# A change to a kernel

A Trainium2 kernel in Tile for eight cores. Each change is traced through the code before it is run; then its result is given, and at the end why.

## The inputs

From the reference program:

~~~python
D_MODEL = 1024
BATCH = 1
SEQ = 256
DEPTH = 2
HEAD_DIM = 64
RET_HEADS = 4
RET_DIM = RET_HEADS * HEAD_DIM
SSD_HEADS = 8
SSD_HEAD_DIM = 64
SSD_INNER = SSD_HEADS * SSD_HEAD_DIM
SSD_GROUPS = 2
SSD_STATE = 64
SSD_CONV = 4
SSD_CONV_DIM = SSD_INNER + 2 * SSD_GROUPS * SSD_STATE
SB_HEADS = 4
SB_DIM = SB_HEADS * HEAD_DIM
D_MIX = RET_DIM + SSD_INNER + SB_DIM
IN_SPLITS = (RET_DIM, RET_DIM, RET_DIM, RET_DIM, SSD_INNER, SSD_CONV_DIM, SSD_HEADS, SB_DIM, SB_DIM, SB_DIM)
D_IN = 4 * RET_DIM + SSD_INNER + SSD_CONV_DIM + SSD_HEADS + 3 * SB_DIM
CHUNK = 128
Q_BLOCK = 128
D_FF = 3584
N_EXPERTS = 8
TOP_K = 2
ROPE_BASE = 10000.0
EPS = 1e-6
N_DENSE = (DEPTH + 1) // 2
N_MOE = DEPTH // 2
kernel_name = 'hybrid_retention_ssd_stickbreaking_moe'
_drawn_inputs = setup_float32
def setup_float32(seed: int = 0) -> dict:
    key = jax.random.key(0)
    ks = jax.random.split(key, 20)
    f32 = jnp.float32
    nrm = lambda k, shape, fan: jax.random.normal(k, shape, f32) * (fan ** -0.5)
    gain = lambda k, shape: 1.0 + 0.02 * jax.random.normal(k, shape, f32)
    dt = jnp.exp(jax.random.uniform(ks[6], (DEPTH, SSD_HEADS), f32) * (math.log(0.1) - math.log(0.001)) + math.log(0.001))
    return {
        'x': jax.random.normal(ks[0], (BATCH, SEQ, D_MODEL), f32),
        'norm1_w': gain(ks[1], (DEPTH, D_MODEL)),
        'w_in': nrm(ks[2], (DEPTH, D_MODEL, D_IN), D_MODEL),
        'ret_norm_w': gain(ks[3], (DEPTH, RET_DIM)),
        'ssd_conv_w': nrm(ks[4], (DEPTH, SSD_CONV, SSD_CONV_DIM), SSD_CONV),
        'ssd_conv_b': 0.01 * jax.random.normal(ks[5], (DEPTH, SSD_CONV_DIM), f32),
        'ssd_dt_bias': dt + jnp.log(-jnp.expm1(-dt)),
        'ssd_a_log': jnp.log(jax.random.uniform(ks[7], (DEPTH, SSD_HEADS), f32, 1.0, 16.0)),
        'ssd_d': gain(ks[8], (DEPTH, SSD_HEADS)),
        'ssd_norm_w': gain(ks[9], (DEPTH, SSD_INNER)),
        'w_out': nrm(ks[10], (DEPTH, D_MIX, D_MODEL), D_MIX),
        'norm2_w': gain(ks[11], (DEPTH, D_MODEL)),
        'ffn_w_gate': nrm(ks[12], (N_DENSE, D_MODEL, D_FF), D_MODEL),
        'ffn_w_up': nrm(ks[13], (N_DENSE, D_MODEL, D_FF), D_MODEL),
        'ffn_w_down': nrm(ks[14], (N_DENSE, D_FF, D_MODEL), D_FF),
        'moe_router': nrm(ks[15], (N_MOE, D_MODEL, N_EXPERTS), D_MODEL),
        'moe_w_gate': nrm(ks[16], (N_MOE, N_EXPERTS, D_MODEL, D_FF), D_MODEL),
        'moe_w_up': nrm(ks[17], (N_MOE, N_EXPERTS, D_MODEL, D_FF), D_MODEL),
        'moe_w_down': nrm(ks[18], (N_MOE, N_EXPERTS, D_FF, D_MODEL), D_FF),
        'final_norm_w': gain(ks[19], (D_MODEL,)),
    }
def setup_float32(seed=0):
    import zlib
    import numpy as np
    out = dict(_drawn_inputs(seed))
    spreads = {}
    factors = {'ret_norm_w': 3.046, 'ssd_conv_b': 3.13, 'ssd_d': 3.156, 'final_norm_w': 2.837}
    for name, (base, spread) in spreads.items():
        noise = np.random.default_rng([zlib.crc32(name.encode()), seed]).standard_normal(out[name].shape)
        drawn = base * np.exp(spread * noise) if base else spread * noise
        out[name] = jnp.asarray(drawn.astype(out[name].dtype))
    for name, factor in factors.items():
        out[name] = (out[name] * factor).astype(out[name].dtype)
    return out
def setup_inputs():
    return {k: jnp.asarray(v).astype(jnp.bfloat16) for k, v in setup_float32(0).items()}
~~~

## The kernel

This version passes the check below. Parts that the changes do not touch are left out, as marked.

~~~python
import ml_dtypes
import numpy as np
import concourse.bass as bass
from concourse import mybir
AF = mybir.ActivationFunctionType
OP = mybir.AluOpType
AX = mybir.AxisListType
BF = mybir.dt.bfloat16
F32 = mybir.dt.float32
I32 = mybir.dt.int32
EIGHT = ("core_a", "core_b", "hbm")
EPS = 1e-6
NEG = -1e30
CAP = 128
NBUF = 14
EXPLN = "natural_log_exp_and_others"
SILU = "silu_and_others"
def input_shard_spec():
    return {
        "norm2_w": (None, EIGHT),
        "ret_norm_w": (None, ("core_a", "core_b")),
        "ssd_dt_bias": (None, EIGHT),
# ... lines 23 to 44 left out
    ident = np.eye(128, dtype=np.float32)
# ... lines 46 to 67 left out
def kernel(tc, ins, outs):
# ... lines 69 to 71 left out
    NB = bt_np.shape[2]
# ... lines 73 to 77 left out
    blk = pid % 2
    grp = pid // 4
    with tc.sbuf_pool(name="cst", bufs=1) as cst, tc.sbuf_pool(name="wbig", bufs=1) as wb, \
            tc.sbuf_pool(name="wk", bufs=1) as wk, tc.psum_pool(name="ps", bufs=1) as pp:
        TAGS = {"A": 4, "B": 2, "C": 1, "W": 1}
        cyc = [0]
        def ps(cols=512, dt=F32, tag=None):
            if tag is None:
                tag = "AAAABBC"[cyc[0] % 7]
                cyc[0] += 1
            return pp.tile([128, cols], dt, name="ps" + tag, tag=tag, bufs=TAGS[tag])
        def wt(shape, dt, name, tag=None, bufs=1):
            return wk.tile(shape, dt, name=name, tag=tag or name, bufs=bufs)
        def cs(shape, dt, name, tag=None):
            return cst.tile(shape, dt, name=name, tag=tag or name, bufs=1)
        def PRE(name):
            tc.keep_in_program_order(nc.scalar.preload_act_table_set(name))
# ... lines 95 to 100 left out
        bt = cs([128, NB], BF, "bt")
        nc.scalar.dma_start(out=bt[:], in_=bt_d[bass.ds(pid, 1)].rearrange("o p f -> p (o f)"))
        PRE(EXPLN)
        w_in = ins["w_in"]
        WD = [[], []]
        def load_win(l):
            src = w_in[l].rearrange("(k p) e -> p k e", p=128)
            wa = wb.tile([128, 2, 8, 256], BF, name=f"wa_{l}", tag="wbuf", bufs=NBUF)
            wc = wb.tile([128, 4096], BF, name=f"wc_{l}", tag="wbuf", bufs=NBUF)
# ... lines 110 to 114 left out
            def ld(dst, src_):
                rec(e.dma_start(out=dst, in_=src_))
            ld(wv[:, :, 128:129], src[:, :, bass.ds(2304 + pid, 1)])
            ld(wv[:, :, 0:64], src[:, :, bass.ds(512 + 64 * hq, 64)])
            ld(wv[:, :, 64:128], src[:, :, bass.ds(2824 + 64 * hq, 64)])
            ld(w1[:, :, 192:256], src[:, :, bass.ds(1536 + 64 * pid, 64)])
            ld(w1[:, :, 128:192], src[:, :, bass.ds(2176 + 64 * grp, 64)])
            ld(w1[:, :, 0:64], src[:, :, bass.ds(2048 + 64 * grp, 64)])
            ld(w1[:, :, 64:128], src[:, :, bass.ds(1024 + 64 * pid, 64)])
            ld(wqk[:, :, 128:192], src[:, :, bass.ds(256 + 64 * hq, 64)])
            ld(wqk[:, :, 0:64], src[:, :, bass.ds(64 * hq, 64)])
            ld(w7[:, :, 64:128], src[:, :, bass.ds(2312 + 64 * hq, 64)])
            ld(w7[:, :, 128:192], src[:, :, bass.ds(2568 + 64 * hq, 64)])
            ld(w7[:, :, 0:64], src[:, :, bass.ds(768 + 64 * hq, 64)])
            for a in (0, 128):
                nc.gpsimd.tensor_copy(wqk[:, :, a + 64:a + 96], wqk[:, :, a + 32:a + 64])
# ... lines 131 to 134 left out
        cvw, cvb = ins["ssd_conv_w"], ins["ssd_conv_b"]
        for (c0, r0, off) in ((64, 23, 64 * pid), (0, 23, 640 + 64 * grp), (0, 13, 512 + 64 * grp)):
            nc.gpsimd.dma_start(out=st_[r0:r0 + 8, c0:c0 + 64], in_=cvw[:, :, bass.ds(off, 64)].rearrange("l k c -> (l k) c"))
            nc.gpsimd.dma_start(out=st_[r0 + 8:r0 + 10, c0:c0 + 64], in_=cvb[:, bass.ds(off, 64)])
        sc_b = cs([128, 3, 2], BF, "sc_b")
        for k, nm in enumerate(("ssd_dt_bias", "ssd_a_log", "ssd_d")):
            nc.gpsimd.dma_start(out=sc_b[:, k, :], in_=ins[nm][:, :].rearrange("l o -> (l o)").partition_broadcast(128))
        W = [load_win(0)]
        ftb = cs([128, 512], F32, "ftb")
        nc.scalar.dma_start(out=ftb[:], in_=ft_d[bass.ds(pid, 1)].rearrange("o p f -> p (o f)"))
        dec, trig = ftb[:, 0:256], ftb[:, 256:512]
        identb = idb[:]
# ... lines 147 to 150 left out
        nc.vector.tensor_copy(f4[:], bt[:, 0:512])
        ident, kkm, triu, negtri = f4[:, 0:128], f4[:, 128:256], f4[:, 256:384], f4[:, 384:512]
        iota = cs([128, 128], F32, "iota")
        nc.gpsimd.tensor_copy(iota[:], iotab)
# ... lines 155 to 170 left out
        def load_wout(l):
            wo = cs([128, 8, 128], BF, f"wo_{l}")
            s = ins["w_out"][l]
            nc.sync.dma_start(out=wo[64:128, :, :], in_=s[256:768, :].rearrange("(r p) d -> p r d", p=64))
            nc.sync.dma_start(out=wo[0:64, 0:4, :], in_=s[0:256, :].rearrange("(r p) d -> p r d", p=64))
            nc.sync.dma_start(out=wo[0:64, 4:8, :], in_=s[768:1024, :].rearrange("(r p) d -> p r d", p=64))
            return wo
        def load_gu(tag, src, cols):
            t = wb.tile([128, 8, 512], BF, name=tag, tag="wbuf", bufs=NBUF)
            s = src.rearrange("(k p) f -> p k f", p=128)
            for hf in range(2):
                PF.append(nc.sync.dma_start(out=t[:, 4 * hf:4 * hf + 4, 0:cols], in_=s[:, 4 * hf:4 * hf + 4, 0:cols]))
            return t
        def load_dn(src, rows):
            t = wb.tile([128, 4, 1024], BF, name="wd", tag="wbuf", bufs=NBUF)
            nf = rows // 128
            for hf in range(2):
                a, b = 2 * hf, min(2 * hf + 2, nf)
                if b > a:
                    PF.append(nc.sync.dma_start(out=t[:, a:b, :], in_=src[a * 128:b * 128, :].rearrange("(f p) d -> p f d", p=128)))
            if rows % 128:
                PF.append(nc.sync.dma_start(out=t[0:rows % 128, nf, :], in_=src[nf * 128:rows, :]))
            return t
# ... lines 194 to 196 left out
        nc.sync.dma_start(out=stl[1:3, :], in_=ins["norm2_w"][:, :])
        nc.sync.dma_start(out=stl[0:1, :], in_=ins["norm1_w"][1:2, bass.ds(128 * pid, 128)])
        WO = [load_wout(0)]
        PF = []
        FG = load_gu("wg", ins["ffn_w_gate"][0], 448)
        nc.sync.dma_start(out=FG[:, :, 448:512], in_=ins["ffn_w_up"][0].rearrange("(k p) f -> p k f", p=128)[:, :, 384:448])
        FU = load_gu("wu", ins["ffn_w_up"][0], 384)
        FD0 = len(PF)
        FD = load_dn(ins["ffn_w_down"][0], 448)
        FD1 = len(PF)
        WO.append(load_wout(1))
        MG, MU, MD = [], [], []
# ... lines 209 to 221 left out
        SYNC = mybir.DependencyInfo(mybir.DependencyClass.Sync, mybir.DependencyReason.DATA)
        nxt = [FD1]
        def gate(dmas, ins_):
            for d in dmas:
                tc.add_manual_dep(d.ins, ins_.ins.name, SYNC, reason="load window")
        def window(n, ins_):
            gate(PF[nxt[0]:nxt[0] + n], ins_)
            nxt[0] += n
        pw = ps(tag="W")
        wmt = cs([128, 512], BF, "wmt")
        nc.vector.memset(wmt[:], 0.0)
        def warm(n):
            for _ in range(n):
                i = nc.tensor.matmul(pw[:, 0:512], lhsT=identb, rhs=wmt[:], start=True, stop=True)
                tc.keep_in_program_order(i)
        def pow_rstd(out, in_):
            nc.scalar.activation(out, in_, AF.Ln, bias=epsb[0:out.shape[0], :])
            nc.scalar.activation(out, out, AF.Exp, scale=-0.5)
        def bcast(rstd, n, tag, ptag=None):
            p = ps(tag=ptag)
            for i in range(n):
                nc.tensor.matmul(p[:, i * 128:(i + 1) * 128], lhsT=rstd[:, i:i + 1].to_broadcast([128, 128]),
                                 rhs=ident, start=True, stop=True)
            sb = wt([128, n * 128], F32, tag)
            nc.scalar.copy(sb[:], p[:, 0:n * 128])
            return sb
        def sigm(e, x):
            nc.scalar.activation(e, x, AF.Exp, scale=-1.0)
            nc.scalar.activation(e, e, AF.Ln, bias=1.0)
            nc.scalar.activation(e, e, AF.Exp, scale=-1.0)
# ... lines 252 to 257 left out
        xn_ = [0]
        def exchange(out_t, in_t, a2a=False):
            kw = {"rearrange": "R p S f -> S p R f"} if a2a else {"repeat": "R p f -> S p R f"}
            xn_[0] += 1
            with tc.collective(replica_groups=G8, shared_outs=[out_t], sems=1, stream=f"x{xn_[0]}") as cc:
                (r,) = cc.sems
                inc = cc.remote_dma_broadcast_einops(out_t, in_t, remote_sem=r, **kw)
                cc.wait_inc(r, inc, acquire=[out_t])
        def stats(gat, c0, n):
            v = gat[:, :, c0:c0 + 4].bitcast(F32)
            ss = wt([128, 2], F32, f"ss{n}")
            nc.vector.tensor_reduce(out=ss[:], in_=v.rearrange("p r b -> p b r"), op=OP.add, axis=AX.X)
            rs = wt([128, 2], F32, f"rs{n}")
            pow_rstd(rs[:], ss[:])
            return rs
        def ssq_pay(sq, scale_col, lo, hi, dst, ptag=None):
            p = ps(tag=ptag)
            for b in range(2):
                nc.tensor.matmul(p[:, b:b + 1], lhsT=sq[lo:hi, b * 128:(b + 1) * 128], rhs=scale_col[lo:hi, :], start=True, stop=True)
            return nc.vector.tensor_copy(dst, p[:, 0:2])
        warm(6)
        rs0 = wt([128, 2], F32, "rs0")
        ms0 = wt([128, 2], F32, "ms0")
        junk = wt([128, 1024], BF, "junk", "J2")
        for b in range(2):
            nc.scalar.activation(junk[:], xtok[:, b, :], AF.Square, scale=1.0 / 32, accum_out=ms0[:, b:b + 1])
        pow_rstd(rs0[:], ms0[:])
        pn1 = ps(1024, BF)
        nc.tensor.transpose(pn1[:, 0:8], stn[:, :], identb[0:8, 0:8])
        n1f = cs([128, 8], F32, "n1f")
        nc.vector.tensor_copy(n1f[:], pn1[:, 0:8])
        xT0 = wt([128, 8, 260], BF, "xT0", "E2")
        for k in range(8):
            p = ps(1024, BF)
# ... lines 292 to 294 left out
        pprm = ps(1024, BF)
        nc.tensor.transpose(pprm[:, 0:64], st_[:, :], identb[0:64, 0:64])
        prm = cs([128, 64], F32, "prm")
        nc.vector.tensor_copy(prm[:], pprm[:, 0:64])
        prl = cs([128, 5], F32, "prl")
        n1o, n2o, hw = prl[:, 0:1], prl[:, 1:3], prl[:, 3:5]
        sc = cs([128, 3, 2], F32, "sc")
        nc.vector.tensor_copy(sc[:], sc_b[:])
        aneg = cs([128, 2], F32, "aneg")
        nc.scalar.activation(aneg[:], sc[:, 1, :], AF.Exp)
        nc.vector.tensor_scalar(out=aneg[:], in0=aneg[:], scalar1=-1.0, scalar2=None, op0=OP.mult)
        dg1, dg2, dgd = [], [], []
        def diags(l, e):
            d2 = cs([128, 4, 128], BF, f"dg2_{l}")
            d1 = cs([64, 4, 64], BF, f"dg1_{l}")
            dd = cs([128, 64], BF, f"dgd_{l}")
            for k in range(4):
                e.tensor_scalar(out=d2[:, k, :], in0=identb, scalar1=prm[:, 23 + 4 * l + k:24 + 4 * l + k], scalar2=None, op0=OP.mult)
            for k in range(4):
                e.tensor_scalar(out=d1[:, k, :], in0=identb[0:64, 0:64], scalar1=prm[0:64, 13 + 4 * l + k:14 + 4 * l + k], scalar2=None, op0=OP.mult)
            e.tensor_scalar(out=dd[64:128, :], in0=identb[64:128, 64:128], scalar1=sc[64:128, 2, l:l + 1], scalar2=None, op0=OP.mult)
            dg1.append(d1)
            dg2.append(d2)
            dgd.append(dd)
        diags(0, nc.vector)
        ncb1 = cs([128, 2, 2], F32, "ncb1")
        nc.vector.tensor_scalar(out=ncb1[:, 0, :], in0=prm[:, 21:23], scalar1=-1.0, scalar2=None, op0=OP.mult)
        nc.vector.tensor_scalar(out=ncb1[:, 1, :], in0=prm[:, 31:33], scalar1=-1.0, scalar2=None, op0=OP.mult)
        xres = wt([128, 256], F32, "xres")
        p = ps(1024, BF)
        for b in range(2):
            nc.tensor.transpose(p[:, b * 128:(b + 1) * 128], xtok[:, b, bass.ds(128 * pid, 128)], identb)
        nc.scalar.copy(xres[:], p[:, 0:256])
        def mixer(l, xT, rs, xres):
            w1, wqk, wv, w7 = W[l]
            V, A, T, G = nc.vector, nc.scalar, nc.tensor, nc.gpsimd
            mm = dict(skip_group_check=True)
            def proj(wt_, c0, m=128, lo=0, tag=None):
                p = ps(tag=tag)
                for k in range(8):
                    T.matmul(p[lo:lo + m, 0:256], lhsT=wt_[:, k, c0:c0 + m], rhs=xT[:, k, 0:256], start=(k == 0), stop=(k == 7))
                return p
            def proj_own(wt_, c0, tag=None):
                p = ps(tag=tag)
                for k in range(8):
                    T.matmul(p[:, 0:128], lhsT=wt_[:, k, c0:c0 + 128], rhs=xT[:, k, bass.ds(128 * blk, 128)], start=(k == 0), stop=(k == 7))
                return p
            s2, s1 = S2[l], S1[l]
            zr = wt([128, 256], F32, "zr")
            dtr = wt([128, 2], F32, "dtr")
            dtm = wt([128, 2], F32, "dtm")
            dt_ = wt([128, 2], F32, "dt_")
            a_ = wt([128, 2], F32, "a_")
            vm = wt([128, 2], F32, "vm")
            vc = wt([128, 2, 64], F32, "vc")
            bv = wt([128, 2, 64], BF, "bv")
            ah = wt([128, 2, 2], BF, "ah")
            nacs = wt([128, 3], F32, "nacs")
            lt = wt([128, 384], F32, "lt")
            trb = wt([128, 256], F32, "trb")
            kb = wt([128, 256], F32, "kb")
            qa = wt([128, 128], F32, "qa")
            kk = wt([128, 256], F32, "kk")
            st = wt([128, 256], F32, "st")
            e2 = wt([128, 256], F32, "e2")
            e1 = wt([64, 256], F32, "e1")
            ez = wt([128, 256], F32, "ez")
            cx = wt([128, 256], BF, "cx")
            bs = wt([64, 256], BF, "bs")
            xdt = wt([128, 2, 64], BF, "xdt")
            mt = wt([128, 384], BF, "mt")
            gy = wt([128, 256], F32, "gy")
            sqs = wt([128, 256], BF, "sqs")
            qb = wt([128, 128], BF, "qb")
            kbb = wt([128, 256], BF, "kbb")
            gr = wt([64, 128], F32, "gr")
            gw = wt([64, 128], F32, "gw")
            zm = wt([128, 256], F32, "zm")
            zc = wt([128, 256], F32, "zc")
            sp = wt([128, 256], F32, "sp")
            ww = wt([128, 256], BF, "ww")
            sqr = wt([64, 128], F32, "sqr")
            rr = wt([64, 128], F32, "rr")
            pay32 = wt([128, 130], F32, "pay")
            pay = pay32[:].bitcast(BF)
            b2, b1 = prm[:, 31 + l:32 + l], prm[0:64, 21 + l:22 + l]
            with tc.manual_schedule(engines={mybir.EngineType.PE, mybir.EngineType.DVE, mybir.EngineType.Activation}):
                pv = ps(tag="A")
                for b in range(2):
                    for k in range(8):
                        T.matmul(pv[:, b * 129:(b + 1) * 129], lhsT=xT[:, k, b * 128:(b + 1) * 128], rhs=wv[:, k, :], start=(k == 0), stop=(k == 7))
                pvv = pv[:, 0:258].rearrange("p (b c) -> p b c", b=2)
                V.tensor_tensor(out=dtr[:], in0=pvv[:, :, 128], in1=rs[:], op=OP.mult)
                V.tensor_scalar(out=dtr[:], in0=dtr[:], scalar1=sc[:, 0, l:l + 1], scalar2=None, op0=OP.add)
                V.scalar_tensor_tensor(out=dtm[:], in0=dtr[:], scalar=-1.0, in1=dtr[:], op0=OP.mult, op1=OP.min)
                A.activation(dtm[:], dtm[:], AF.Exp)
                A.activation(dtm[:], dtm[:], AF.Ln, bias=1.0)
                V.tensor_reduce(out=vm[:], in_=pvv[:, :, 0:64], op=OP.add, axis=AX.X)
                V.tensor_scalar(out=vm[:], in0=vm[:], scalar1=1.0 / 64, scalar2=None, op0=OP.mult)
                g2 = proj(w1, 128, tag="A")
                V.scalar_tensor_tensor(out=dt_[:], in0=dtr[:], scalar=0.0, in1=dtm[:], op0=OP.max, op1=OP.add)
                V.tensor_scalar(out=a_[:], in0=dt_[:], scalar1=aneg[:, l:l + 1], scalar2=None, op0=OP.mult)
                V.tensor_copy(ah[:, 0, :], a_[:])
# ... lines 398 to 404 left out
                pa = ps(tag="B")
                T.matmul(pa[:, 0:128], lhsT=identb, rhs=lnegb, start=True, stop=False, **mm)
                T.matmul(pa[:, 256:384], lhsT=identb, rhs=lnegb, start=False, stop=False, **mm)
                for q in range(2):
                    T.matmul(pa[:, 0:128], lhsT=ah[:, q, 0:1].to_broadcast([128, 128]), rhs=triub, start=False, stop=(q == 1), **mm)
                    T.matmul(pa[:, 128:384], lhsT=ah[:, q, 1:2].to_broadcast([128, 128]), rhs=triu2b, start=False, stop=(q == 1), **mm)
                    T.matmul(pa[:, 384:386], lhsT=triub, rhs=ah[:, q, :], start=False, stop=(q == 1), **mm)
                    T.matmul(pa[:, 386:387], lhsT=lowb, rhs=ah[:, q, 0:1], start=False, stop=(q == 1), **mm)
                V.tensor_tensor(out=s1[:, 3:259], in0=g1[0:64, 0:256], in1=rb[0:64, :], op=OP.mult)
                V.tensor_tensor(out=zr[64:128, :], in0=g1[64:128, 0:256], in1=rb[64:128, :], op=OP.mult)
# ... lines 415 to 432 left out
                A.activation(lt[:, 256:384], pa[:, 256:384], AF.Exp, bias=nacs[:, 1:2])
                V.scalar_tensor_tensor(out=qb[64:128, :], in0=g7[64:128, 0:128], scalar=0.125, in1=rb[64:128, bass.ds(128 * blk, 128)], op0=OP.mult, op1=OP.mult)
                V.tensor_tensor(out=gr[:], in0=g7[0:64, 0:128], in1=rb[0:64, bass.ds(128 * blk, 128)], op=OP.mult)
                g8 = proj(w7, 128, 64, 64, tag="A")
                V.tensor_tensor(out=kbb[64:128, :], in0=g8[64:128, 0:256], in1=rb[64:128, :], op=OP.mult)
                g5 = proj(wqk, 128, tag="A")
                V.scalar_tensor_tensor(out=cx[:], in0=pc2[:, 0:256], scalar=b2, in1=e2[:], op0=OP.add, op1=OP.mult)
                V.scalar_tensor_tensor(out=bs[:], in0=pc2[0:64, 256:512], scalar=b1, in1=e1[:], op0=OP.add, op1=OP.mult)
                pz = ps(tag="C")
                for b in range(2):
                    c_ = slice(b * 128, (b + 1) * 128)
                    T.matmul(pz[:, c_], lhsT=identb, rhs=sbm[:, c_], start=(b == 0), stop=False, **mm)
                    T.matmul(pz[:, c_], lhsT=kbb[64:128, c_], rhs=qb[64:128, :], start=False, stop=True, **mm)
                A.copy(zc[:], pz[:, 0:256])
                V.tensor_tensor(out=kb[:], in0=g5[:, 0:256], in1=trb[:], op=OP.mult)
                g3 = proj_own(wqk, 0, tag="A")
# ... lines 449 to 457 left out
                pk = ps(tag="A")
                T.matmul(pk[:, 0:256], lhsT=kkm, rhs=kb[:], start=True, stop=True)
                V.tensor_tensor(out=qa[:], in0=g3[:, 0:128], in1=trb[:, bass.ds(128 * blk, 128)], op=OP.mult)
                A.activation(zm[:], zm[:], AF.Exp)
                A.activation(ez[64:128, :], ez[64:128, :], AF.Ln, bias=1.0)
                A.copy(kk[:], pk[:, 0:256])
                A.activation(zm[:], zm[:], AF.Ln, bias=1.0)
                A.activation(gw[:], gw[:], AF.Ln, bias=1.0)
# ... lines 466 to 468 left out
                for b in range(2):
                    V.tensor_scalar(out=xdt[:, b, :], in0=px[:, b * 64:(b + 1) * 64], scalar1=dt_[:, b:b + 1], scalar2=None, op0=OP.mult)
                V.tensor_tensor(out=mt[:], in0=pcb[:, 0:384], in1=lt[:], op=OP.mult)
                pst = ps(tag="A")
                for b in range(2):
                    T.matmul(pst[:, b * 128:(b + 1) * 128], lhsT=kk[:, b * 128:(b + 1) * 128], rhs=qa[:], start=True, stop=True)
                V.scalar_tensor_tensor(out=sp[:], in0=zc[:], scalar=0.0, in1=zm[:], op0=OP.max, op1=OP.add)
                py = ps(tag="A")
                T.matmul(py[64:128, 0:256], lhsT=dgd[l][64:128, :], rhs=cx[64:128, :], start=True, stop=False, **mm)
                T.matmul(py[64:128, 0:256], lhsT=xdt[:, 0, :], rhs=mt[:, 0:256], start=False, stop=False, **mm)
                T.matmul(py[64:128, 128:256], lhsT=xdt[:, 1, :], rhs=mt[:, 256:384], start=False, stop=True, **mm)
                V.tensor_tensor(out=st[:], in0=pst[:, 0:256], in1=dec, op=OP.mult)
                if l == 0:
                    ppl = ps(1024, BF, tag="B")
                    nc.tensor.transpose(ppl[:, 0:5], stl[0:5, :], identb[0:5, 0:5])
                    nc.vector.tensor_copy(prl[:], ppl[:, 0:5])
                V.scalar_tensor_tensor(out=gr[:], in0=gr[:], scalar=hw[0:64, l:l + 1], in1=gw[:], op0=OP.mult, op1=OP.mult)
                T.matmul(pz[:, 0:128], lhsT=negtri, rhs=sp[:, 0:128], start=False, stop=True, **mm)
                T.matmul(pz[:, 0:128], lhsT=nones[:], rhs=sp[:, 128:256], start=False, stop=True, **mm)
                T.matmul(pz[:, 128:256], lhsT=negtri, rhs=sp[:, 128:256], start=False, stop=True, **mm)
                A.activation(ww[:], pz[:, 0:256], AF.Exp)
                V.tensor_tensor(out=gy[64:128, :], in0=py[64:128, 0:256], in1=ez[64:128, :], op=OP.mult)
                pr = ps(tag="A")
                for b in range(2):
                    T.matmul(pr[0:64, 0:128], lhsT=vc[:, b, :], rhs=st[:, b * 128:(b + 1) * 128], start=(b == 0), stop=(b == 1))
                A.activation(sqr[:], pr[0:64, 0:128], AF.Square)
                A.activation(sqs[64:128, :], gy[64:128, :], AF.Square)
                po = ps(tag="B")
                for b in range(2):
                    T.matmul(po[0:64, 0:128], lhsT=bv[:, b, :], rhs=ww[:, b * 128:(b + 1) * 128], start=(b == 0), stop=(b == 1))
                pvr = ps(tag="A")
                T.matmul(pvr[0:64, 0:128], lhsT=j64[:], rhs=sqr[:], start=True, stop=True)
                V.tensor_tensor(out=gr[:], in0=pr[0:64, 0:128], in1=gr[:], op=OP.mult)
                pow_rstd(rr[:], pvr[0:64, 0:128])
                V.tensor_scalar(out=pay[64:128, 0:256], in0=gy[64:128, :], scalar1=hw[64:128, l:l + 1], scalar2=None, op0=OP.mult)
                V.tensor_copy(pay[0:64, 128:256], po[0:64, 0:128])
                ssq_pay(sqs, s256, 64, 128, pay[:, 256:260].bitcast(F32), "B")
                rin = V.tensor_tensor(out=pay[0:64, 0:128], in0=gr[:], in1=rr[:], op=OP.mult)
            warm(7)
            window(*((4, rin) if l == 0 else (4, rin)))
            mg32 = wt([128, 8, 130], F32, f"mg{l}", "E1" if l else "E0")
            exchange(mg32[:], pay32[:])
            mg = mg32[:].bitcast(BF)
            sv = mg[:, :, 256:260].bitcast(F32)
            gs = wt([128, 4], F32, "gs")
            for g in range(2):
                nc.vector.tensor_reduce(out=gs[:, 2 * g:2 * g + 2], in_=sv[:, 4 * g:4 * g + 4, :].rearrange("p r b -> p b r"), op=OP.add, axis=AX.X)
            pow_rstd(gs[:], gs[:])
            wo = WO[l]
            p0, p1, pp2 = ps(), ps(), ps()
            for r in range(4):
                nc.tensor.matmul(p0[:, 0:256], lhsT=wo[64:128, r, :], rhs=mg[64:128, r, 0:256], start=(r == 0), stop=(r == 3))
            for r in range(4):
                nc.tensor.matmul(p1[:, 0:256], lhsT=wo[64:128, 4 + r, :], rhs=mg[64:128, 4 + r, 0:256], start=(r == 0), stop=(r == 3))
            gb = ps()
            for i in range(4):
                nc.tensor.matmul(gb[:, i * 128:(i + 1) * 128], lhsT=gs[:, i:i + 1].to_broadcast([128, 128]), rhs=ident, start=True, stop=True)
            for h in range(4):
                nc.tensor.matmul(pp2[:, 0:256], lhsT=wo[0:64, h, :], rhs=mg[0:64, 2 * h:2 * h + 2, 0:128], start=(h == 0), stop=False)
            for h in range(4):
                nc.tensor.matmul(pp2[:, 0:256], lhsT=wo[0:64, 4 + h, :], rhs=mg[0:64, 2 * h:2 * h + 2, 128:256], start=False, stop=(h == 3))
            warm(4)
            t0 = wt([128, 256], F32, "t0")
            t1 = wt([128, 256], F32, "t1")
            xn = wt([128, 256], F32, f"xmix{l}")
            nc.scalar.copy(t0[:], p0[:, 0:256])
            nc.scalar.copy(t1[:], p1[:, 0:256])
            nc.vector.tensor_tensor(out=t0[:], in0=t0[:], in1=gb[:, 0:256], op=OP.mult)
            nc.vector.tensor_tensor(out=t1[:], in0=t1[:], in1=gb[:, 256:512], op=OP.mult)
            nc.vector.tensor_tensor(out=t0[:], in0=t0[:], in1=t1[:], op=OP.add)
            nc.vector.tensor_tensor(out=t0[:], in0=t0[:], in1=xres[:], op=OP.add)
            nc.vector.tensor_tensor(out=xn[:], in0=pp2[:, 0:256], in1=t0[:], op=OP.add)
            return xn
        def send_x(x, wcol, n):
            pay32 = wt([128, 130], F32, f"payx{n}")
            pay = pay32[:].bitcast(BF)
            sq = wt([128, 256], BF, "sqx")
            nc.scalar.activation(sq[:], x[:], AF.Square)
            nc.vector.tensor_scalar(out=pay[:, 0:256], in0=x[:], scalar1=wcol, scalar2=None, op0=OP.mult)
            rin = ssq_pay(sq, s1024, 0, 128, pay[:, 256:260].bitcast(F32))
            if n == 1:
                gate(WD[1], rin)
                window(2, rin)
            else:
                window(10, rin)
            warm(9 if n == 1 else 6)
            g32 = wt([128, 8, 130], F32, f"gx{n}", "E0" if n == 2 else "E1")
            exchange(g32[:], pay32[:])
            return g32[:].bitcast(BF)
        x1 = mixer(0, xT0, rs0, xres)
        h1 = send_x(x1, n2o[:, 0:1], 1)
        diags(1, nc.gpsimd)
        nc.gpsimd.tensor_scalar(out=rtr[:], in0=rt_b[:], scalar1=n2o[:, 1:2], scalar2=None, op0=OP.mult)
        rs1 = stats(h1, 256, 1)
        PRE(SILU)
        rb1 = bcast(rs1, 2, "rb")
        pd = [ps(tag="A") for _ in range(4)]
        act = wt([128, 4, 256], BF, "act0", "J2")
        for j in range(4):
            m = 128 if j < 3 else 64
            pgu = ps(tag="BBC"[j % 3])
            for k in range(8):
                nc.tensor.matmul(pgu[:, 0:256], lhsT=FG[:, k, j * 128:(j + 1) * 128], rhs=h1[:, k, 0:256], start=(k == 0), stop=(k == 7))
            if j < 3:
                for k in range(8):
                    nc.tensor.matmul(pgu[:, 256:512], lhsT=FU[:, k, j * 128:(j + 1) * 128], rhs=h1[:, k, 0:256], start=(k == 0), stop=(k == 7))
            fa = wt([128, 256], F32, "fa", bufs=2)
            nc.vector.tensor_tensor(out=fa[0:m], in0=pgu[0:m, 0:256], in1=rb1[0:m], op=OP.mult)
            nc.scalar.activation(fa[0:m], fa[0:m], AF.Silu)
            up = pgu[:, 256:512] if j < 3 else pgu[64:128, 0:256]
            nc.vector.tensor_tensor(out=act[0:m, j, :], in0=up, in1=fa[0:m], op=OP.mult)
            for d in range(8):
                nc.tensor.matmul(pd[d // 2][:, (d % 2) * 256:(d % 2) * 256 + 256], lhsT=FD[0:m, j, d * 128:(d + 1) * 128], rhs=act[0:m, j, :],
                                 start=(j == 0 and d % 2 == 0), stop=(j == 3), skip_group_check=True)
        fpay = wt([128, 8, 256], BF, "fpay", "P1")
        for q in range(4):
            dst = fpay[:, 2 * q:2 * q + 2, :]
# ... lines 586 to 588 left out
            else:
                nc.scalar.copy(dst, src)
        window(2, rin)
        warm(8)
        frec = wt([128, 8, 256], BF, "frec", "E2")
        exchange(frec[:], fpay[:], a2a=True)
        PRE(EXPLN)
# ... lines 596 to 599 left out
        nc.vector.tensor_tensor(out=x2[:], in0=pf[:, 0:256], in1=rb1[:], op=OP.mult)
        nc.vector.tensor_tensor(out=x2[:], in0=x2[:], in1=x1[:], op=OP.add)
        h2 = send_x(x2, n1o, 2)
        rs2 = stats(h2, 256, 2)
# ... lines 604 to 609 left out
        for b in range(2):
            nc.tensor.transpose(pt[:, b * 128:(b + 1) * 128], x3[:, b * 128:(b + 1) * 128], ident)
        pl = ps()
        for b in range(2):
# ... lines 614 to 616 left out
        nc.vector.tensor_tensor(out=mpay[:, 0:256].rearrange("p (b d) -> p b d", b=2), in0=pt[:, 0:256].rearrange("p (b d) -> p b d", b=2),
                                in1=n2row[:].rearrange("p (o d) -> p o d", o=1).to_broadcast([128, 2, 128]), op=OP.mult)
        rin = nc.scalar.copy(mpay[:, 256:292].bitcast(F32), pl[:, 0:18])
        window(len(PF), rin)
        x3t = wt([128, 256], F32, "x3t")
        nc.scalar.copy(x3t[:], pt[:, 0:256])
        yT = [ps(tag="A"), ps(tag="A")]
        pg = [ps(tag="A"), ps(tag="A")]
        pu = [ps(tag="B"), ps(tag="B")]
        for t in pg + pu + yT:
            tc.keep_in_program_order(nc.tensor.matmul(t[:], lhsT=identb, rhs=wmt[:], start=True, stop=True))
        mgx32 = wt([128, 8, 146], F32, "mgx", "E2")
        exchange(mgx32[:], mpay32[:])
        mgx = mgx32[:].bitcast(BF)
        st18 = wt([128, 18], F32, "st18")
        nc.vector.tensor_reduce(out=st18[:], in_=mgx[:, :, 256:292].bitcast(F32).rearrange("p r c -> p c r"), op=OP.add, axis=AX.X)
        lgr = st18[:, 2:18].rearrange("p (b e) -> p b e", b=2)
        top = wt([128, 2, 8], F32, "top")
        for b in range(2):
            nc.vector.max(out=top[:, b, :], in_=lgr[:, b, :])
        mskb = wt([128, 2, 8], BF, "mskb")
        nc.vector.tensor_tensor(out=mskb[:], in0=lgr, in1=top[:, :, 1:2].to_broadcast([128, 2, 8]), op=OP.is_ge)
        ppos = ps(tag="C")
        nc.tensor.matmul(ppos[:, 0:8], lhsT=striub, rhs=mskb[:, 0, :], start=True, stop=True)
        nc.tensor.matmul(ppos[:, 8:16], lhsT=striub, rhs=mskb[:, 1, :], start=True, stop=False)
        nc.tensor.matmul(ppos[:, 8:16], lhsT=onesb[:], rhs=mskb[:, 0, :], start=False, stop=True)
        nc.tensor.matmul(ppos[:, 16:24], lhsT=onesb[:], rhs=mskb[:, 0, :], start=True, stop=False)
        nc.tensor.matmul(ppos[:, 16:24], lhsT=onesb[:], rhs=mskb[:, 1, :], start=False, stop=True)
        pos = wt([128, 2, 8], F32, "pos")
        nc.vector.scalar_tensor_tensor(out=pos[:], in0=ppos[:, 0:16].rearrange("p (b e) -> p b e", b=2), scalar=1.0, in1=mskb[:], op0=OP.add, op1=OP.mult)
        nc.vector.tensor_scalar(out=pos[:], in0=pos[:], scalar1=-1.0, scalar2=None, op0=OP.add)
        poso = wt([128, 2], F32, "poso")
        nc.vector.tensor_copy(poso[:], pos[:, :, bass.ds(pid, 1)].rearrange("p b o -> p (b o)"))
        oh = wt([128, 2, CAP], BF, "oh")
        for b in range(2):
            nc.vector.tensor_scalar(out=oh[:, b, :], in0=iota[:], scalar1=poso[:, b:b + 1], scalar2=None, op0=OP.is_equal)
        cnt = wt([128, 1], I32, "cnt")
        nc.vector.tensor_scalar(out=cnt[:], in0=ppos[:, bass.ds(16 + pid, 1)], scalar1=float(CAP), scalar2=32.0, op0=OP.min, op1=OP.max)
        cmx = wt([128, 1], I32, "cmx")
        nc.vector.tensor_reduce(out=cmx[:], in_=ppos[:, 16:24], op=OP.max, axis=AX.X)
        posb = wt([128, 2, 8], BF, "posb")
        nc.gpsimd.tensor_copy(posb[:], pos[:])
        rs3 = wt([128, 2], F32, "rs3")
        pow_rstd(rs3[:], st18[:, 0:2])
        hn = wt([128, 2, 8, 128], BF, "hn", "P1")
        nc.scalar.mul(hn[:, 0], mgx[:, :, 0:128], rs3[:, 0:1])
        nc.vector.tensor_scalar(out=hn[:, 1], in0=mgx[:, :, 128:256], scalar1=rs3[:, 1:2], scalar2=None, op0=OP.mult)
        hg = wt([128, 8, CAP], BF, "hg")
        for q in range(2):
# ... lines 666 to 672 left out
            if q:
                nc.scalar.copy(dst, src)
            else:
                nc.vector.tensor_copy(dst, src)
# ... lines 677 to 679 left out
        nc.gpsimd.tensor_tensor(out=g2_[:], in0=top[:, :, 1], in1=top[:, :, 0], op=OP.subtract)
        nc.vector.tensor_copy(le[:], lgr[:, :, bass.ds(pid, 1)].rearrange("p b o -> p (b o)"))
        nc.vector.tensor_tensor(out=le[:], in0=le[:], in1=top[:, :, 0], op=OP.subtract)
        nc.gpsimd.tensor_tensor(out=le[:], in0=le[:], in1=rs3[:], op=OP.mult)
        nc.gpsimd.tensor_tensor(out=g2_[:], in0=g2_[:], in1=rs3[:], op=OP.mult)
        nc.scalar.activation(ge[:], le[:], AF.Exp)
        nc.scalar.activation(g2_[:], g2_[:], AF.Exp)
        nc.vector.tensor_scalar(out=g2_[:], in0=g2_[:], scalar1=1.0, scalar2=None, op0=OP.add)
        nc.vector.reciprocal(g2_[:], g2_[:])
        nc.vector.tensor_tensor(out=ge[:], in0=ge[:], in1=g2_[:], op=OP.mult)
# ... lines 690 to 698 left out
        nc.vector.tensor_copy(gslot[:], pgs[:, 0:1])
        nreg = nc.values_load(cnt[0:1, 0:1], engines=[mybir.EngineType.PE], min_val=32, max_val=CAP)
        sr = nc.tensor.shape_register(0)
        nc.tensor.move_shape([sr], [[(1, nreg)]])
        S = wt([128, 8, 256], BF, "S")
        def gate_up(c):
            for (pt_, wt_) in ((pg[c % 2], MG[c]), (pu[c % 2], MU[c])):
                for j in range(4):
                    for k in range(8):
                        nc.tensor.matmul(pt_[:, j * CAP:(j + 1) * CAP].shape_from_register(sr), lhsT=wt_[:, k, j * 128:(j + 1) * 128],
                                         rhs=hg[:, k, :].shape_from_register(sr), start=(k == 0), stop=(k == 7))
            ma = wt([128, 512], F32, "ma", bufs=2)
            am = wt([128, 4, CAP], BF, "am", bufs=3)
            nc.scalar.activation(ma[:], pg[c % 2][:], AF.Silu)
            nc.vector.tensor_tensor(out=am[:].rearrange("p j s -> p (j s)"), in0=pu[c % 2][:], in1=ma[:], op=OP.mult)
            return am
        def down(c, am):
            jd = [(j, d) for j in range(4) for d in range(8)] if c < 6 else [(j, d) for d in range(8) for j in range(4)]
            for j, d in jd:
                    nc.tensor.matmul(yT[d // 4][:, (d % 4) * CAP:(d % 4 + 1) * CAP].shape_from_register(sr), lhsT=MD[c][:, j, d * 128:(d + 1) * 128],
                                     rhs=am[:, j, :].shape_from_register(sr), start=(c == 0 and j == 0 and d % 4 == 0), stop=(c == 6 and j == 3), skip_group_check=True)
        def build_s(q):
            p = ps(tag="C")
            for e in range(2):
                for b in range(2):
                    nc.tensor.matmul(p[:, (2 * e + b) * 128:(2 * e + b + 1) * 128], lhsT=posb[:, b, 2 * q + e:2 * q + e + 1].to_broadcast([128, 128]),
                                     rhs=identb, start=True, stop=True)
            nc.vector.tensor_scalar(out=S[:, 2 * q:2 * q + 2, :].rearrange("p e t -> p (e t)"), in0=p[:], scalar1=pidx[:, 0:1], scalar2=None, op0=OP.is_equal)
        def second_pass():
            pos2 = wt([128, 2], F32, "pos2")
            nc.vector.tensor_scalar(out=pos2[:], in0=poso[:], scalar1=-float(CAP), scalar2=None, op0=OP.add)
            oh2 = wt([128, 2, CAP], BF, "oh")
            for b in range(2):
# ... lines 732 to 744 left out
            PRE(SILU)
            yac = wt([128, 8 * CAP], F32, "yac", "E2")
            nc.vector.memset(yac[:], 0.0)
            with tc.For_i(0, 3584, 512) as f0:
                wg = wb.tile([128, 8, 512], BF, name="wg", tag="wbuf", bufs=NBUF)
                wu = wb.tile([128, 8, 512], BF, name="wu", tag="wbuf", bufs=NBUF)
                wd = wb.tile([128, 4, 1024], BF, name="wd", tag="wbuf", bufs=NBUF)
                for t_, nm in ((wg, "moe_w_gate"), (wu, "moe_w_up")):
                    nc.sync.dma_start(out=t_[:], in_=ins[nm][0, 0].rearrange("(k p) f -> p k f", p=128)[:, :, bass.ds(f0, 512)])
                nc.sync.dma_start(out=wd[:], in_=ins["moe_w_down"][0, 0][bass.ds(f0, 512), :].rearrange("(f p) d -> p f d", p=128))
                pg2, pu2 = ps(tag="B"), ps(tag="B")
                for pt_, wt_ in ((pg2, wg), (pu2, wu)):
                    for j in range(4):
                        for k in range(8):
                            nc.tensor.matmul(pt_[:, j * CAP:(j + 1) * CAP], lhsT=wt_[:, k, j * 128:(j + 1) * 128], rhs=hg2[:, k, :],
                                             start=(k == 0), stop=(k == 7))
                ma = wt([128, 512], F32, "ma", bufs=2)
# ... lines 762 to 764 left out
                y2 = [ps(tag="A"), ps(tag="A")]
# ... lines 766 to 769 left out
                for hf in range(2):
                    v = yac[:, hf * 512:(hf + 1) * 512]
                    nc.vector.tensor_tensor(out=v, in0=v, in1=y2[hf][:], op=OP.add)
            yTs2 = wt([128, 8, CAP], BF, "yTs", "J2")
            ypay2 = wt([128, 8, 128], BF, "ypay", "gb")
            for hf in range(2):
                nc.vector.tensor_copy(yTs2[:, 4 * hf:4 * hf + 4, :], yac[:, hf * 512:(hf + 1) * 512].rearrange("p (d s) -> p d s", d=4))
# ... lines 777 to 782 left out
            pid2 = wt([128, 1], F32, "pid2")
            nc.vector.tensor_scalar(out=pid2[:], in0=pidx[:], scalar1=float(CAP), scalar2=None, op0=OP.add)
            for q in range(4):
                p = ps(tag="C")
                for e in range(2):
                    for b in range(2):
                        nc.tensor.matmul(p[:, (2 * e + b) * 128:(2 * e + b + 1) * 128], lhsT=posb[:, b, 2 * q + e:2 * q + e + 1].to_broadcast([128, 128]),
                                         rhs=identb, start=True, stop=True)
                nc.vector.tensor_scalar(out=S2_[:, 2 * q:2 * q + 2, :].rearrange("p e t -> p (e t)"), in0=p[:], scalar1=pid2[:, 0:1], scalar2=None, op0=OP.is_equal)
# ... lines 792 to 794 left out
            for b in range(2):
                for e in range(8):
                    nc.tensor.matmul(p[:, b * 128:(b + 1) * 128], lhsT=S2_[:, e, b * 128:(b + 1) * 128], rhs=yrec2[:, e, :], start=(e == 0), stop=(e == 7))
            xm = nc.scalar.copy(x3t[:], p[:, 0:256])
            gate([nc.scalar.preload_act_table_set(EXPLN)], xm)
            nc.vector.tensor_tensor(out=x4[:], in0=x4[:], in1=x3t[:], op=OP.add)
# ... lines 801 to 839 left out
        def send_y():
            for b in range(2):
                nc.scalar.activation(junk2[:], x4[:, b * 128:(b + 1) * 128], AF.Square, scale=1.0 / 32, accum_out=ms4[:, b:b + 1])
                nc.vector.tensor_tensor(out=epay[:, b * 128:(b + 1) * 128], in0=x4[:, b * 128:(b + 1) * 128], in1=fnw[:], op=OP.mult)
            nc.vector.tensor_copy(epay[:, 256:260].bitcast(F32), ms4[:])
            exchange(eg32[:], epay32[:])
# ... lines 846 to 859 left out
~~~

## The check

Each version is built for the chip and then run in the instruction-level simulator with its race detector on. The run must end, and the outputs must be finite and agree with the reference within bounds. A version can fail by a data race, a semaphore race, a deadlock, NaN or inf, wrong values, a read of memory that it has not written, or a refusal by the build. The simulator fills memory that was never written with NaN and refuses most reads of bytes that still belong to an earlier tile. Tile gives a tile its slot at its first write; tiles of one tag take their slots in the order in which the code first writes them, while other ready work may be reordered; a deadlock over slots is found when the kernel is built. The race detector takes semaphore waits and drains, with what follows from them, as order. Queue order serves between TensorE's matmuls and transposes, except in the row-tile case below; on another engine it does not order a compute instruction's write after an earlier compute instruction's read, whatever the distance. It also counts as data races, when nothing orders them, two engines on one PSUM bank and 32-partition quadrant, reads included; two matmuls from different row tiles of one tiling mode into one bank and quadrant; and two Pool instructions in which different Q7 cores both read or both write the same 16 partitions, the cores being counted from each operand's start partition. A wait on an engine's compute instruction covers its earlier compute instructions. Most reads of SBUF or PSUM bytes last written under another tensor's name are refused, padding included.

## Change 1, to the kernel above

~~~diff
--- before.py
+++ after.py
@@ -337,8 +337,10 @@
             def proj_own(wt_, c0, tag=None):
                 p = ps(tag=tag)
                 for k in range(8):
-                    T.matmul(p[:, 0:128], lhsT=wt_[:, k, c0:c0 + 128], rhs=xT[:, k, bass.ds(128 * blk, 128)], start=(k == 0), stop=(k == 7))
+                    T.matmul(p[:, 0:128], lhsT=wt_[:, k, c0:c0 + 128], rhs=xo[:, k, :], start=(k == 0), stop=(k == 7))
                 return p
+            xo = wt([128, 8, 128], BF, "xo", "E2")
+            G.tensor_copy(xo[:], xT[:, :, bass.ds(128 * blk, 128)])
             s2, s1 = S2[l], S1[l]
             zr = wt([128, 256], F32, "zr")
             dtr = wt([128, 2], F32, "dtr")
@@ -511,33 +513,30 @@
             mg = mg32[:].bitcast(BF)
             sv = mg[:, :, 256:260].bitcast(F32)
             gs = wt([128, 4], F32, "gs")
-            for g in range(2):
-                nc.vector.tensor_reduce(out=gs[:, 2 * g:2 * g + 2], in_=sv[:, 4 * g:4 * g + 4, :].rearrange("p r b -> p b r"), op=OP.add, axis=AX.X)
-            pow_rstd(gs[:], gs[:])
             wo = WO[l]
-            p0, p1, pp2 = ps(), ps(), ps()
-            for r in range(4):
-                nc.tensor.matmul(p0[:, 0:256], lhsT=wo[64:128, r, :], rhs=mg[64:128, r, 0:256], start=(r == 0), stop=(r == 3))
-            for r in range(4):
-                nc.tensor.matmul(p1[:, 0:256], lhsT=wo[64:128, 4 + r, :], rhs=mg[64:128, 4 + r, 0:256], start=(r == 0), stop=(r == 3))
-            gb = ps()
-            for i in range(4):
-                nc.tensor.matmul(gb[:, i * 128:(i + 1) * 128], lhsT=gs[:, i:i + 1].to_broadcast([128, 128]), rhs=ident, start=True, stop=True)
-            for h in range(4):
-                nc.tensor.matmul(pp2[:, 0:256], lhsT=wo[0:64, h, :], rhs=mg[0:64, 2 * h:2 * h + 2, 0:128], start=(h == 0), stop=False)
-            for h in range(4):
-                nc.tensor.matmul(pp2[:, 0:256], lhsT=wo[0:64, 4 + h, :], rhs=mg[0:64, 2 * h:2 * h + 2, 128:256], start=False, stop=(h == 3))
-            warm(4)
             t0 = wt([128, 256], F32, "t0")
             t1 = wt([128, 256], F32, "t1")
             xn = wt([128, 256], F32, f"xmix{l}")
-            nc.scalar.copy(t0[:], p0[:, 0:256])
-            nc.scalar.copy(t1[:], p1[:, 0:256])
-            nc.vector.tensor_tensor(out=t0[:], in0=t0[:], in1=gb[:, 0:256], op=OP.mult)
-            nc.vector.tensor_tensor(out=t1[:], in0=t1[:], in1=gb[:, 256:512], op=OP.mult)
-            nc.vector.tensor_tensor(out=t0[:], in0=t0[:], in1=t1[:], op=OP.add)
-            nc.vector.tensor_tensor(out=t0[:], in0=t0[:], in1=xres[:], op=OP.add)
-            nc.vector.tensor_tensor(out=xn[:], in0=pp2[:, 0:256], in1=t0[:], op=OP.add)
+            with tc.manual_schedule(engines={mybir.EngineType.PE, mybir.EngineType.DVE, mybir.EngineType.Activation}):
+                pp2, p0, p1, gb = ps(tag="A"), ps(tag="A"), ps(tag="A"), ps(tag="A")
+                T.matmul(pp2[:, 0:256], lhsT=ident, rhs=xres[:], start=True, stop=False)
+                for g in range(2):
+                    V.tensor_reduce(out=gs[:, 2 * g:2 * g + 2], in_=sv[:, 4 * g:4 * g + 4, :].rearrange("p r b -> p b r"), op=OP.add, axis=AX.X)
+                pow_rstd(gs[:], gs[:])
+                for r in range(4):
+                    T.matmul(p0[:, 0:256], lhsT=wo[64:128, r, :], rhs=mg[64:128, r, 0:256], start=(r == 0), stop=(r == 3))
+                    T.matmul(pp2[:, 0:256], lhsT=wo[0:64, r, :], rhs=mg[0:64, 2 * r:2 * r + 2, 0:128], start=False, stop=False)
+                for r in range(4):
+                    T.matmul(p1[:, 0:256], lhsT=wo[64:128, 4 + r, :], rhs=mg[64:128, 4 + r, 0:256], start=(r == 0), stop=(r == 3))
+                    T.matmul(pp2[:, 0:256], lhsT=wo[0:64, 4 + r, :], rhs=mg[0:64, 2 * r:2 * r + 2, 128:256], start=False, stop=(r == 3))
+                for i in range(4):
+                    T.matmul(gb[:, i * 128:(i + 1) * 128], lhsT=gs[:, i:i + 1].to_broadcast([128, 128]), rhs=ident, start=True, stop=True)
+                A.copy(t0[:], p0[:, 0:256])
+                A.copy(t1[:], p1[:, 0:256])
+                V.tensor_tensor(out=t0[:], in0=t0[:], in1=gb[:, 0:256], op=OP.mult)
+                V.tensor_tensor(out=t1[:], in0=t1[:], in1=gb[:, 256:512], op=OP.mult)
+                V.tensor_tensor(out=t0[:], in0=t0[:], in1=t1[:], op=OP.add)
+                V.tensor_tensor(out=xn[:], in0=pp2[:, 0:256], in1=t0[:], op=OP.add)
             return xn
         def send_x(x, wcol, n):
             pay32 = wt([128, 130], F32, f"payx{n}")
~~~

### Trace

**1. Hunks, in order.**
- Hunk 1a: `proj_own` takes `rhs=xo[:, k, :]` in place of `xT[:, k, bass.ds(128 * blk, 128)]`. It touches one PSUM tile per call and the new SBUF tile `xo`.
- Hunk 1b: new `xo = wt([128, 8, 128], BF, "xo", "E2")`, filled by `G.tensor_copy(xo[:], xT[:, :, bass.ds(128 * blk, 128)])`. It touches pool `wk`, tag "E2", and the Pool engine.
- Hunk 2a: the `gs` reductions, `pow_rstd`, the output matmuls and the combine move into a second `tc.manual_schedule`. `warm(4)` goes.
- Hunk 2b: `p0, p1, pp2, gb` take tag "A" explicitly instead of the cycled tags.
- Hunk 2c: the residual enters `pp2` through `lhsT=ident, rhs=xres[:]`, and the VectorE add of `xres` goes.

**2. `proj_own` operands.** `xo` is `[128, 8, 128]` bf16, so `xo[:, k, :]` is 128 partitions by 128 columns for k = 0, 3 and 7. The output `p[:, 0:128]` has 128 columns. The weight slice is `wt_[:, k, c0:c0 + 128]`, so K = 128. Shapes agree. The bytes of `xo` are all written by the one copy, 8 x 128 columns per partition, before any `proj_own` in code order. Nothing unwritten is read, provided the copy can run.

**3. The copy on Pool.** Source and destination are both SBUF bf16, which GpSimd may read and write; no PSUM is involved. With `blk` 0 or 1 the offset is 0 or 128, ending at most at column 256 of 260. In bounds. Both operands start at partition 0, so each Q7 core stays on its own 16 partitions. Engine legality closes here.

**4. Which slot does `xo` take?** `wt(shape, dt, name, tag=None, bufs=1)` calls `wk.tile(shape, dt, name=name, tag=tag or name, bufs=bufs)`. The call passes tag "E2" and no `bufs`, so "E2" has one slot. Size: `xo` is 8 x 128 x 2 = 2048 bytes, below `xT0` at 8 x 260 x 2 = 4160 and `mgx` at 8 x 146 x 4 = 4672, so the pool does not grow. Space is no question; sharing is.

**5. Who holds "E2" when `xo` is first written?** `xT0 = wt([128, 8, 260], BF, "xT0", "E2")` is the first tile of that tag. Its writes lie in the k loop before the mixer, whose body is partly left out. The call is `x1 = mixer(0, xT0, rs0, xres)`, so for l = 0 the parameter `xT` is `xT0` itself. The question is whether `xT0` can be finished before the copy writes `xo`.

The copy reads `xT`, that is `xT0`. A slot frees only after every accessor of its tile has run. The copy is an accessor of `xT0`, and its output needs the slot that `xT0` occupies. So the copy waits for the release of `xT0`, and that release waits for the copy. The cycle closes on a single instruction.

**6. Could another order break the cycle?** Later readers of `xT0` are numerous: `lhsT=xT[:, k, b * 128:(b + 1) * 128]` in the `pv` loop, and `rhs=xT[:, k, 0:256]` in each `proj`, such as `g2 = proj(w1, 128, tag="A")` and `g5 = proj(wqk, 128, tag="A")`. They follow the copy in code order and also hold the slot. Even if all of them were reordered ahead of the copy, the copy's own read remains. Tiles of one tag are first written in code order, so `xo` cannot precede `xT0` either, and `xo` needs `xT0`'s data. With `bufs=1` no second slot exists. No schedule resolves it.

**7. Second call, l = 1.** `h2 = send_x(x2, n1o, 2)` returns a view of `g32` with tag "E0" for n = 2. Assuming the unseen call passes `h2` as the first call passes `xT0`, the source would be in "E0" and `xo` in "E2", whose earlier tile `frec` was consumed for `x2`. That use would form no such cycle. It does not rescue the first call, which is built into the same program.

**8. Tags of the output stage.** "A" has four buffers, and `pp2, p0, p1, gb` take four. Earlier "A" tiles such as `pr` and `pvr` have their last readers in the first scheduled block, before this stage: `V.tensor_tensor(out=gr[:], in0=pr[0:64, 0:128] ...)` and `pow_rstd(rr[:], pvr[0:64, 0:128])`. First writes come in the order `pp2`, `p0`, `p1`, `gb`, as named. All four stay live until the combine, and no fifth "A" tile is asked for inside the block. No PSUM deadlock comes from this hunk.

**9. Accumulation in `pp2`.** The first matmul has `start=True` over columns 0 to 255 and all 128 partitions. The eight later ones have `start=False`, four from `[0:64]` with columns `0:128` of `mg` and four with `128:256`; each rhs is 2 x 128 = 256 columns. The last, r = 3, has `stop=True`. The interleaved `p0` and `p1` matmuls use `start` in other banks, so they clear nothing of `pp2`. The PSUM page of the Trainium skill says a clear covers only the bank written. `ident` and `xres` are both fp32; the product adds `xres` once, replacing the removed add.

**10. Row tiles.** `p0` and `p1` take rows 64 to 127; the K = 64 matmuls of `pp2` take rows 0 to 63. They sit in different banks, so no two row tiles of one mode meet in one bank. `gb` has four K = 128 groups in disjoint columns, each a single matmul, so a cleared bit harms no sum.

**11. Order across engines in the combine.** ScalarE reads `p0` and `p1`; VectorE reads `gb` and then `pp2`. The banks differ, and each read depends on its matmuls through the tile. `gs` is written by the two reductions, then by Ln and Exp in place, then read by the `gb` matmuls. The code order matches these dependencies on every engine. The removed `warm(4)` only wrote the spare bank `pw`, so no data wait went with it.

**12. Weighing.** The output stage holds up as a sum and as an allocation. The `xo` tile does not: on every schedule its first write waits for a slot whose release waits for that same write. This is a cycle over slots, and such a cycle is found while the kernel is built, ahead of any race or value. Left-out lines could matter only by changing `xT0`'s tag or slot count, and both are printed. The forecast is a deadlock over tag "E2" at the first mixer call.

Verdict before the run: it deadlocks (chance of passing: 3 in 100).

### Result

The version deadlocked.

~~~text
concourse.bass_interp.DeadlockException: Deadlock detected!
Tile gx2_878 (needed by I-880, InstRemoteDMABroadcastHostgenTriggerAnt from kernel.py::262) is waiting for a slot of tag 'E0' of pool 'wk' (bufs=1); all of that tag's slots are held by mg0_624.
Tile mg1_1133 (needed by I-1135, InstRemoteDMABroadcastHostgenTriggerAnt from kernel.py::262) is waiting for a slot of tag 'E1' of pool 'wk' (bufs=1); all of that tag's slots are held by gx1_689.
Tile xo_377 (needed by I-378, InstTensorCopy from kernel.py::343) is waiting for a slot of tag 'E2' of pool 'wk' (bufs=1); all of that tag's slots are held by xT0_314.
If the tiles on a line above must be live at the same time, raise bufs= for their tag or give some of them another tag.
Core 0, ins I-199, InstDMACopy from kernel.py::182 deadlocked waiting for instruction I-615, InstTensorTensor from kernel.py::508 to complete in instruction I-199
Core 0, ins I-200, InstDMACopy from kernel.py::182 deadlocked waiting for instruction I-615, InstTensorTensor from kernel.py::508 to complete in instruction I-200
Core 0, ins I-202, InstDMACopy from kernel.py::182 deadlocked waiting for instruction I-199, InstDMACopy from kernel.py::182 to start in instruction I-202
Core 0, ins I-203, InstDMACopy from kernel.py::182 deadlocked waiting for instruction I-199, InstDMACopy from kernel.py::182 to start in instruction I-203
Core 0, ins I-206, InstDMACopy from kernel.py::116 deadlocked waiting for instruction I-679, InstTensorCopy from kernel.py::277 to complete in instruction I-206
Core 0, ins I-206, InstDMACopy from kernel.py::116 deadlocked waiting for instruction I-202, InstDMACopy from kernel.py::182 to start in instruction I-206
Core 0, ins I-207, InstDMACopy from kernel.py::116 deadlocked waiting for instruction I-679, InstTensorCopy from kernel.py::277 to complete in instruction I-207
Core 0, ins I-207, InstDMACopy from kernel.py::116 deadlocked waiting for instruction I-206, InstDMACopy from /
~~~

## Trying a fix

Steps 5 and 6 found this: xo_377's line names I-378, the copy at 343, and xT0_314 holding the one "E2" slot. The "E0", "E1" and DMA lines follow from it. A repair needs another slot; "J2" has the exact 2048 bytes, with junk finished earlier.

~~~diff
--- before.py
+++ after.py
@@ -340,5 +340,5 @@
                     T.matmul(p[:, 0:128], lhsT=wt_[:, k, c0:c0 + 128], rhs=xo[:, k, :], start=(k == 0), stop=(k == 7))
                 return p
-            xo = wt([128, 8, 128], BF, "xo", "E2")
+            xo = wt([128, 8, 128], BF, "xo", "J2")
             G.tensor_copy(xo[:], xT[:, :, bass.ds(128 * blk, 128)])
             s2, s1 = S2[l], S1[l]
~~~

In "J2" the printed order is junk, xo, act0, xo, yTs; each earlier tile ends without needing the next, so the copy no longer waits for its own source. All are 2048 bytes per partition, so space stays level. Left-out users of "J2" and the shifted cycle of untagged PSUM tiles, four fewer per mixer, are the remaining risks, with any race on Pool that the deadlock hid. They weigh little against a pass. Chance of passing: 82 in 100.

The patched version passed the check.

The run confirms that moving `xo` off "E2" ends the deadlock; the 'E0', 'E1' and DMA lines went with it. The patched version was not run on a chip. The patch cures the fault and gives up no part of the change; `xo` now takes turns with `junk` and `act0`. "P1", whose printed tiles are 4096 bytes, looks like another place. That "J2" has no conflicting left-out user was a guess when tried, and no hunk was run alone.

## Why change 1 failed

The rule comes from the message and the code: a tile cannot be written from a tile that holds the only slot of its tag, because the slot frees only after every accessor, the writing copy included.

Before the change, `proj_own` read its half of `xT` in place, so the mixer asked for no tile of the source's tag while the source was still being read.

On a chip. The build stops while the instructions are being ordered, so no program exists and nothing reaches a chip.

The trace in hindsight. The forecast was right, and by the real cause. Steps 4 and 5 decided it, and step 6 rightly showed that no reordering helps. The sizes in step 4 recount.

Step 7 rests on left-out lines: that `frec` was consumed for `x2`, and how the second mixer call is made. Step 5 did not see the writes of `xT0`, partly left out.

The patched version keeps the residual matmul in `pp2`, the four "A" tiles and the interleaved groups, so its run closes the doubts of steps 8 to 11 for the check. Step 1 noted that the cycled tags go, but the trace did not follow the shift of `cyc` for later `ps()` calls; the patched version passed with it.

To carry over. When a change adds a tile under an existing tag with `bufs=1`, list which tile holds that slot at the first write, following function parameters to the tile passed in. If the writing instruction, or anything that must wait for it, reads that tile, the slot can never free.
